# A change to a kernel

A Trainium2 kernel in raw Bass. Each change is traced through the code before it is run; then its result is given, and at the end why.

## The inputs

From the reference program:

~~~python
D_MODEL = 1024
BATCH = 1
SEQ = 512
DEPTH = 2
N_A_LAYERS = DEPTH // 2
N_B_LAYERS = DEPTH - N_A_LAYERS
EPS = 1e-5
N_MOD = 9
D_FF = 2816
FFN_HALF = 0.5
SSM_EXPAND = 2
D_INNER = SSM_EXPAND * D_MODEL
SSM_HEADDIM = 64
SSM_HEADS = D_INNER // SSM_HEADDIM
SSM_GROUPS = 8
SSM_STATE = 128
CONV_WIDTH = 4
CHUNK = 128
CONV_DIM = D_INNER + 2 * SSM_GROUPS * SSM_STATE
IN_PROJ_DIM = D_INNER + CONV_DIM + SSM_HEADS
ATT_HEADS = 16
KV_HEADS = 4
HEAD_DIM = 64
WINDOW = 128
kernel_name = "yoco_mamba2_swa_sink_macaron_adaln"
_drawn_inputs = setup_inputs
def setup_inputs(seed: int = 0) -> dict:
    key = jax.random.key(seed)
    ks = jax.random.split(key, 32)
    f32 = jnp.float32
    nrm = lambda k, shape, s: jax.random.normal(k, shape, f32) * s
    D = D_MODEL
    dt0 = jnp.exp(jax.random.uniform(ks[10], (N_A_LAYERS, SSM_HEADS), f32,
                                     np.log(1e-3), np.log(1e-1)))
    dt_bias = dt0 + jnp.log(-jnp.expm1(-dt0))
    return {
        "x": nrm(ks[0], (BATCH, SEQ, D), 1.0),
        "c": nrm(ks[1], (BATCH, D), 1.0),
        "ffn_norm_w": 1.0 + nrm(ks[2], (DEPTH, 2, D), 0.02),
        "ffn_w_gu": nrm(ks[3], (DEPTH, 2, D, 2 * D_FF), D ** -0.5),
        "ffn_w_down": nrm(ks[4], (DEPTH, 2, D_FF, D), D_FF ** -0.5),
        "mod_w": nrm(ks[5], (DEPTH, D, N_MOD * D), 0.5 * D ** -0.5),
        "mod_b": nrm(ks[6], (DEPTH, N_MOD * D), 0.02),
        "mix_norm_w": 1.0 + nrm(ks[7], (DEPTH, D), 0.02),
        "ssm_w_in": nrm(ks[8], (N_A_LAYERS, D, IN_PROJ_DIM), D ** -0.5),
        "ssm_conv_w": nrm(ks[9], (N_A_LAYERS, CONV_WIDTH, CONV_DIM), CONV_WIDTH ** -0.5),
        "ssm_conv_b": nrm(ks[11], (N_A_LAYERS, CONV_DIM), 0.02),
        "ssm_dt_bias": dt_bias,
        "ssm_a_log": jnp.log(jax.random.uniform(ks[12], (N_A_LAYERS, SSM_HEADS), f32, 1.0, 16.0)),
        "ssm_d": 1.0 + nrm(ks[13], (N_A_LAYERS, SSM_HEADS), 0.1),
        "ssm_norm_w": 1.0 + nrm(ks[14], (N_A_LAYERS, D_INNER), 0.02),
        "ssm_w_out": nrm(ks[15], (N_A_LAYERS, D_INNER, D), D_INNER ** -0.5),
        "kv_norm_w": 1.0 + nrm(ks[16], (D,), 0.02),
        "kv_mod_w": nrm(ks[17], (D, 2 * D), 0.5 * D ** -0.5),
        "kv_mod_b": nrm(ks[18], (2 * D,), 0.02),
        "w_kv": nrm(ks[19], (D, 2 * KV_HEADS * HEAD_DIM), D ** -0.5),
        "b_kv": nrm(ks[20], (2 * KV_HEADS * HEAD_DIM,), 0.02),
        "attn_w_q": nrm(ks[21], (N_B_LAYERS, D, ATT_HEADS * HEAD_DIM), D ** -0.5),
        "attn_b_q": nrm(ks[22], (N_B_LAYERS, ATT_HEADS * HEAD_DIM), 0.02),
        "attn_sinks": nrm(ks[23], (N_B_LAYERS, ATT_HEADS), 0.5),
        "attn_w_o": nrm(ks[24], (N_B_LAYERS, ATT_HEADS * HEAD_DIM, D), (ATT_HEADS * HEAD_DIM) ** -0.5),
        "attn_b_o": nrm(ks[25], (N_B_LAYERS, D), 0.02),
        "final_norm_w": 1.0 + nrm(ks[26], (D,), 0.02),
    }
def setup_inputs(seed=0):
    import zlib
    import numpy as np
    out = dict(_drawn_inputs(seed))
    spreads = {}
    factors = {'ffn_norm_w': 8.0,
     'mix_norm_w': 6.58,
     'ssm_conv_b': 21.217,
     'ssm_d': 200.0,
     'ssm_norm_w': 26.613,
     'kv_norm_w': 21.356,
     'kv_mod_b': 8.0,
     'b_kv': 64.0,
     'attn_b_q': 8.0,
     'attn_sinks': 200.0,
     'attn_b_o': 64.0,
     'final_norm_w': 23.397}
    for name, (base, spread) in spreads.items():
        noise = np.random.default_rng([zlib.crc32(name.encode()), seed]).standard_normal(out[name].shape)
        drawn = base * np.exp(spread * noise) if base else spread * noise
        out[name] = __import__('jax').numpy.asarray(drawn.astype(out[name].dtype))
    for name, factor in factors.items():
        out[name] = (out[name] * factor).astype(out[name].dtype)
    return out
~~~

## The kernel

This version passes the check below. Parts that the changes do not touch are left out, as marked.

~~~python
from contextlib import ExitStack
import concourse.bass as bass
from concourse import mybir
F32 = mybir.dt.float32
F32R = mybir.dt.float32r
ALU = mybir.AluOpType
ACT = mybir.ActivationFunctionType
AX = mybir.AxisListType
P = 128
D = 1024
T = 512
DT = D // P
FF = 2816
FT = FF // P
DIN = 2048
HEADS, GROUPS, HPG, HDIM = 32, 8, 4, 64
NCH = T // P
KV, QH = 4, 16
EPS = 1e-5
MASKED = -3.0e38
RING = 4
ONE = 1
SLAB = 8 * P
GU_SLABS = 2 * FT
DOWN_SPJ = 3
FFN_SLABS = GU_SLABS + DOWN_SPJ * DT
IN_SLABS = 6 * GROUPS
OUT_SLABS = 2 * DT
KV_SLABS = 4
Q_SLABS = DT
O_SLABS = DT
S_FFN0 = 0
S_IN = S_FFN0 + FFN_SLABS
S_OUT = S_IN + IN_SLABS
S_FFN1 = S_OUT + OUT_SLABS
S_KV = S_FFN1 + FFN_SLABS
S_FFN2 = S_KV + KV_SLABS
S_Q = S_FFN2 + FFN_SLABS
S_O = S_Q + Q_SLABS
S_FFN3 = S_O + O_SLABS
SLABS = S_FFN3 + FFN_SLABS
(M_SH1A, M_SC1A, M_G1A, M_SHMA, M_SCMA, M_GMA, M_SH2A, M_SC2A, M_G2A, M_KVSH, M_KVSC,
 M_SH1B, M_SC1B, M_G1B, M_SHMB, M_SCMB, M_GMB, M_SH2B, M_SC2B, M_G2B) = range(20)
NMOD = 20
MOD_FIRST = 2
MOD_GU = GU_SLABS // 8
MOD_DOWN = 4
MOD_FFN = MOD_GU + MOD_DOWN
COLS = {}
# ... lines 50 to 55 left out
NCOLS = _at
SSM_CONV = GROUPS * 4 * 5
NSSM = SSM_CONV + 16 + 16
NROWS_S = 2 * HEADS
NROWS_A = KV * HDIM + QH
def trunk(nc, w_stream, w_mod, w_dt, x_in, cols_in, ssm_cols_in, ssm_rows_in, att_rows_in, out):
    ctx = ExitStack()
    with ctx:
        def sem(name):
            return ctx.enter_context(nc.semaphore(name))
        def sb(stack, name, shape, dt=F32):
            return stack.enter_context(nc.sbuf_tensor(name, shape, dt))
# ... lines 68 to 71 left out
        w_hi_sb = sb(ctx, "w_hi_sb", [P, RING, SLAB], F32R)
        w_lo_sb = sb(ctx, "w_lo_sb", [P, RING, SLAB], F32R)
        tmp = sb(ctx, "tmp", [P, 2, T])
# ... lines 75 to 84 left out
        def col(name):
            return cols[:, COLS[name][0]:COLS[name][1]]
        with ExitStack() as s:
            mod_raw = sb(s, "mod_raw", [P, 2, D])
            mod_acc = sb(s, "mod_acc", [P, D])
            a_hi = sb(s, "a_hi", [P, FT, T], F32R)
            a_lo = sb(s, "a_lo", [P, FT, T], F32R)
        with ExitStack() as s:
            sb(s, "gap0", [P, 3 * D])
# ... lines 94 to 117 left out
                after = sb(r, "after", [P, P])
            ta_hi = sb(s, "ta_hi", [P, HPG, P], F32R)
            ta_lo = sb(s, "ta_lo", [P, HPG, P], F32R)
            el = sb(s, "el", [P, HPG, P])
            ee = sumsq[:, :].rearrange("p (h l) -> p h l", h=HPG)
            gm_t = sb(s, "gm_t", [P, P])
            b_tok = sb(s, "b_tok", [P, P])
            x_pad = sb(s, "x_pad", [P, 2, 2, P])
            x_dec = sb(s, "x_dec", [P, HPG, HDIM])
            state = sb(s, "state", [P, 2, 2, P])
            chunk_dec = sb(s, "chunk_dec", [P, HPG])
        with ExitStack() as s:
            k_all = sb(s, "k_all", [P, 2, T])
            v_all = sb(s, "v_all", [P, NCH, KV * HDIM])
            att_rows = sb(s, "att_rows", [P, NROWS_A])
            with ExitStack() as r:
                sb(r, "gap", [P, 2 * D])
                hkv_hi = sb(r, "hkv_hi", [P, DT, T], F32R)
                hkv_lo = sb(r, "hkv_lo", [P, DT, T], F32R)
            q_all = sb(s, "q_all", [P, DT, T])
            q_cur = sb(s, "q_cur", [P, 2, T])
            k_pad = sb(s, "k_pad", [P, 2, P + T])
            v_pad = sb(s, "v_pad", [P, NCH, 2, P])
            o_hi = sb(s, "o_hi", [P, DT, T], F32R)
            o_lo = sb(s, "o_lo", [P, DT, T], F32R)
            probs = sb(s, "probs", [P, 3, 4, 2 * P])
            probs_t = sb(s, "probs_t", [P, 2, 4, P])
            mask = sb(s, "mask", [P, 2, 2, 2 * P])
            ident_a = sb(s, "ident_a", [P, P])
            bq8 = sb(s, "bq8", [P, DT])
            gb_o = sb(s, "gb_o", [P, DT])
            stat4 = sb(s, "stat4", [P, 3, 6, 4])
        bank = [ctx.enter_context(nc.psum_tensor(f"bank{i}", [P, T], F32)) for i in range(8)]
        raw_loaded = [sem(f"raw_loaded{i}") for i in range(RING)]
        w_hi, w_lo, slab_used = sem("w_hi"), sem("w_lo"), sem("slab_used")
        in_loaded, x_loaded, ssm_loaded, att_loaded = sem("in_loaded"), sem("x_loaded"), sem("ssm_loaded"), sem("att_loaded")
        consts, c_ready = sem("consts"), sem("c_ready")
        mod_loaded = [sem("mod_loaded0"), sem("mod_loaded1")]
        first_loaded = [sem(f"first_loaded{i}") for i in range(8 * MOD_FIRST)]
        first_sq_ready = sem("first_sq_ready")
        mod_step, mod_mm, mod_col = sem("mod_step"), sem("mod_mm"), sem("mod_col")
        col_step = sem("col_step")
        ss_step, sq_ready, x_ready, stat_done, rs_step = (
            sem("ss_step"), sem("sq_ready"), sem("x_ready"), sem("stat_done"), sem("rs_step"))
        t_ready, h_hi_ready, h_lo_ready = sem("t_ready"), sem("h_hi_ready"), sem("h_lo_ready")
        silu_done, a_ready, a_hi_ready, a_lo_ready = (
            sem("silu_done"), sem("a_ready"), sem("a_hi_ready"), sem("a_lo_ready"))
        out_ready, out_stored = sem("out_ready"), sem("out_stored")
        block = ctx.enter_context(nc.Block())
        def load_slab(sp, n, slot):
            sp.wait_ge(w_lo, n - RING + 1)
            sp.dma_start(raw[:, slot, :], w_stream[n]).then_inc(raw_loaded[slot], 16)
        def prep_hi(act, b4, l, width=SLAB):
            s = l % RING
            act.wait_ge(raw_loaded[s], 16 * (b4 + l // RING) + 16)
            act.wait_ge(slab_used, 4 * b4 + l + 1)
            nc.scalar.activation(w_hi_sb[:, s, 0:width], raw[:, s, 0:width], ACT.Copy).then_inc(w_hi, 1)
        def prep_lo(dve, b4, l, width=SLAB):
            s = l % RING
            dve.wait_ge(w_hi, 4 * b4 + l + 1)
            nc.vector.tensor_tensor(w_lo_sb[:, s, 0:width], raw[:, s, 0:width], w_hi_sb[:, s, 0:width],
                                    ALU.subtract).then_inc(w_lo, 1)
        def product3(ps, s_hi, s_lo, m_hi, m_lo, start, stop):
            nc.tensor.matmul(ps, s_hi, m_hi, start=start, stop=False)
            nc.tensor.matmul(ps, s_hi, m_lo, start=False, stop=False)
            return nc.tensor.matmul(ps, s_lo, m_hi, start=False, stop=stop)
        def use_slab(pe, b4, l, ps, m_hi, m_lo, k0=0, tiles=8, ktiles=8, ready=None):
            s = l % RING
            pe.wait_ge(w_lo, 4 * b4 + l + 1)
            for k in range(tiles):
                if ready is not None:
                    ready(k0 + k)
                w = slice(k * P, (k + 1) * P)
                mm = product3(ps, w_hi_sb[:, s, w], w_lo_sb[:, s, w], m_hi[:, k0 + k, :], m_lo[:, k0 + k, :],
                              k0 + k == 0, k0 + k == ktiles - 1)
            mm.then_inc(slab_used, 1)
        def use_pair(pe, b4, l, banks, m_hi, m_lo, ready=None):
            for k in range(8):
                if ready is not None:
                    ready(k)
                w = slice(k * P, (k + 1) * P)
                for q in range(2):
                    s = (l + q) % RING
                    if k == 0:
                        pe.wait_ge(w_lo, 4 * b4 + l + q + 1)
                    mm = product3(banks[q][:, :], w_hi_sb[:, s, w], w_lo_sb[:, s, w], m_hi[:, k, :], m_lo[:, k, :],
                                  k == 0, k == 7)
                    if k == 7:
                        mm.then_inc(slab_used, 1)
        def mod_block(dve, v, k, first=False):
            if first:
                dve.wait_ge(first_loaded[8 * v + k], 16)
                w = first_mod[:, 8 * v + k, :]
            else:
                dve.wait_ge(mod_loaded[k % 2], 16 * (4 * (v - MOD_FIRST) + k // 2) + 16)
                w = mod_raw[:, k % 2, :]
            if k == 0:
                if not first or v > 0:
                    dve.wait_ge(mod_mm, v)
                nc.vector.tensor_scalar(mod_acc[:, :], w, c_act[:, 0:1], None, ALU.mult).then_inc(mod_step, 1)
            else:
                dve.wait_ge(mod_step, 8 * v + k)
                nc.vector.scalar_tensor_tensor(mod_acc[:, :], w, c_act[:, k:k + 1], mod_acc[:, :],
                                               ALU.mult, ALU.add).then_inc(mod_step, 1)
        def mod_sum(pe, v, first=False):
            pe.wait_ge(mod_step, 8 * v + 8)
            if not first:
                pe.wait_ge(mod_col, v)
            for j in range(DT):
                mm = nc.tensor.matmul(bank[7][:, j:j + 1], mod_acc[:, j * P:(j + 1) * P], ones[:, 0:1],
                                      start=True, stop=True)
            mm.then_inc(mod_mm, 1)
        def mod_collect(dve, v):
            dve.wait_ge(mod_mm, v + 1)
            b = cols[:, COLS["modb"][0]:COLS["modb"][1]].rearrange("p (v j) -> p v j", j=DT)
            nc.vector.tensor_tensor(mod[:, v, :], bank[7][:, 0:DT], b[:, v, :], ALU.add).then_inc(mod_col, 1)
        def load_mod(sp, m, slot, first=False):
            if not first:
                sp.wait_ge(mod_step, m - 1)
            sp.dma_start(mod_raw[:, slot, :], w_mod[m]).then_inc(mod_loaded[slot], 16)
        def square(act, st, j):
            nc.scalar.activation(tmp[:, 0, :], x[:, j, :], ACT.Square).then_inc(sq_ready, 1)
        def clear_sum(dve):
            nc.vector.memset(sumsq[:, :], 0.0)
            nc.vector.memset(tmp[:, 0, :], 0.0).then_inc(ss_step, 1)
        def add_square(dve, st, j):
            dve.wait_ge(sq_ready, ONE + 8 * (st - 1) + j)
            dve.wait_ge(ss_step, 9 * (st - 1) + j + 1)
            nc.vector.tensor_tensor(sumsq[:, :], sumsq[:, :], tmp[:, 0, :], ALU.add).then_inc(ss_step, 1)
        def stat_tensor(pe, st):
            pe.wait_ge(ss_step, 9 * st)
            nc.tensor.matmul(bank[6][:, :], ones[:, :], sumsq[:, :], start=True, stop=False)
            pe.wait_ge(sq_ready, ONE + 8 * st)
            nc.tensor.matmul(bank[6][:, :], ones[:, :], tmp[:, 0, :], start=False, stop=True).then_inc(stat_done, 1)
        def rstd_scalar(act, st):
            nc.scalar.activation(spare[:, 10 + st:11 + st], eps[:, 0:1], ACT.Ln)
            act.wait_ge(stat_done, st + 1)
            nc.scalar.activation(rstd[:, :], bank[6][:, :], ACT.Ln, bias=eps[:, 0:1], scale=1.0 / D).then_inc(rs_step, 1)
            act.wait_ge(rs_step, 2 * st + 1)
            nc.scalar.activation(rstd[:, :], rstd[:, :], ACT.Exp, scale=-0.5).then_inc(rs_step, 1)
        def columns_vector(dve, count, sc, w):
            nc.vector.scalar_tensor_tensor(scale_col[:, :], mod[:, sc, :], 1.0, w, ALU.add, ALU.mult).then_inc(col_step, 1)
            dve.wait_ge(col_step, count)
        def norm_vector(dve, st, hs, sh, hi, lo):
            def rest(j):
                dve.wait_ge(h_hi_ready, 8 * hs + j + 1)
                nc.vector.scalar_tensor_tensor(lo[:, j, :], tmp[:, j % 2, :], mod[:, sh, j:j + 1], hi[:, j, :],
                                               ALU.add, ALU.subtract).then_inc(h_lo_ready, 1)
            dve.wait_ge(rs_step, 2 * st + 2)
            for j in range(DT):
                if 8 * hs + j > 1:
                    dve.wait_ge(h_lo_ready, 8 * hs + j - 1)
                nc.vector.scalar_tensor_tensor(tmp[:, j % 2, :], x[:, j, :], scale_col[:, j:j + 1], rstd[:, :],
                                               ALU.mult, ALU.mult).then_inc(t_ready, 1)
                if j:
                    rest(j - 1)
            rest(DT - 1)
        def norm_scalar(act, hs, sh, hi):
            for j in range(DT):
                act.wait_ge(t_ready, 8 * hs + j + 1)
                nc.scalar.activation(hi[:, j, :], tmp[:, j % 2, :], ACT.Identity, bias=mod[:, sh, j:j + 1],
                                     ).then_inc(h_hi_ready, 1)
        def project_turns(eng, body, last, turn):
            turns = DT // body
            if not last:
                with eng.Fori(0, turns) as i:
                    turn(i, False)
            else:
                with eng.Fori(0, turns - 1) as i:
                    turn(i, False)
                turn(turns - 1, True)
        def widths(l, spj):
            return 6 * P if spj == DOWN_SPJ and l % spj == spj - 1 else SLAB
        def project_tensor(pe, n0, ktiles, spj, body, m_hi, m_lo, ready, st, last=False, mod0=None):
            def turn(i, _):
                b4 = n0 // 4 + i * (body * spj // RING)
                for jj in range(body):
                    if spj == 1:
                        pe.wait_ge(x_ready, 8 * (st - 1) + body * i + jj - 1)
                    for s in range(spj):
                        if mod0 is not None and jj % 2 == 1 and s == spj - 1:
                            mod_sum(pe, mod0 + 2 * i + jj // 2)
                        use_slab(pe, b4, jj * spj + s, bank[4 + jj % 2][:, :], m_hi, m_lo, 8 * s,
                                 min(8, ktiles - 8 * s), ktiles, ready if jj == 0 else None)
            project_turns(pe, body, last, turn)
            stat_tensor(pe, st)
        def project_scalar(act, n0, spj, body, st, last=False):
            def turn(i, end):
                b4 = n0 // 4 + i * (body * spj // RING)
                for jj in range(body):
                    for s in range(spj):
                        l = jj * spj + s + 2
                        if not end or l < body * spj:
                            prep_hi(act, b4, l, widths(l, spj))
                    j = body * i + jj
                    act.wait_ge(x_ready, 8 * (st - 1) + j + 1)
                    square(act, st, j)
            project_turns(act, body, last, turn)
        def project_vector(dve, n0, spj, body, gate, st, last=False, mod0=None):
            clear_sum(dve)
            def turn(i, end):
                b4 = n0 // 4 + i * (body * spj // RING)
                for jj in range(body):
                    v = None if mod0 is None else mod0 + 2 * i + jj // 2
                    at = 5 * (jj % 2)
                    for s in range(spj):
                        if v is not None:
                            mod_block(dve, v, at + s)
                        l = jj * spj + s + 2
                        if not end or l < body * spj:
                            prep_lo(dve, b4, l, widths(l, spj))
                    if v is not None:
                        for k in range(at + spj, 8 if jj % 2 else 5):
                            mod_block(dve, v, k)
                        if jj % 2 == 1:
                            mod_collect(dve, v)
                    j = body * i + jj
                    add_square(dve, st, j)
                    dve.wait_ge(slab_used, RING + 4 * b4 + (jj + 1) * spj)
                    nc.vector.scalar_tensor_tensor(x[:, j, :], bank[4 + jj % 2][:, :], gate(j), x[:, j, :],
                                                   ALU.mult, ALU.add).then_inc(x_ready, 1)
            project_turns(dve, body, last, turn)
            if mod0 is not None:
                dve.wait_ge(mod_col, mod0 + MOD_DOWN)
        def ffn_turns(eng, mod0, turn):
            turns = FT // 2
            if mod0 is None:
                with eng.Fori(0, turns) as i:
                    turn(i, None, 0)
            else:
                with eng.Fori(0, MOD_GU) as v:
                    for part in range(2):
                        turn(2 * v + part, mod0 + v, part)
                turn(turns - 1, None, 0)
        def down_mod(mod0):
            return None if mod0 is None else mod0 + MOD_GU
        def ffn_tensor(pe, k, n0, hs, st, mod0=None, last=False):
            def turn(i, v, part):
                b4 = n0 // 4 + i
                for u in range(2):
                    use_pair(pe, b4, 2 * u, bank[2 * u:2 * u + 2], h_hi, h_lo,
                             (lambda j: pe.wait_ge(h_lo_ready, 8 * hs + j + 1)) if u == 0 else None)
                if part == 1:
                    mod_sum(pe, v)
            ffn_turns(pe, mod0, turn)
            project_tensor(pe, n0 + GU_SLABS, FT, DOWN_SPJ, 4, a_hi, a_lo,
                           lambda f: pe.wait_ge(a_lo_ready, ONE + FT * k + f + 1), st, last, down_mod(mod0))
        def ffn_scalar(act, k, n0, st, mod0=None, last=False):
            def turn(i, v, part):
                b4 = n0 // 4 + i
                for u in range(2):
                    f = 2 * i + u
                    prep_hi(act, b4, 2 * u + 2)
                    prep_hi(act, b4, 2 * u + 3)
                    act.wait_ge(slab_used, RING + 4 * b4 + 2 * u + 1)
                    act.wait_ge(a_ready, ONE + FT * k + f)
                    nc.scalar.activation(tmp[:, 0, :], bank[2 * u][:, :], ACT.Silu).then_inc(silu_done, 1)
                    act.wait_ge(a_ready, ONE + FT * k + f + 1)
                    nc.scalar.activation(a_hi[:, f, :], tmp[:, 1, :], ACT.Copy).then_inc(a_hi_ready, 1)
            ffn_turns(act, mod0, turn)
            project_scalar(act, n0 + GU_SLABS, DOWN_SPJ, 4, st, last)
        def ffn_vector(dve, k, n0, g, st, mod0, cols_before, last=False):
            def turn(i, v, part):
                b4 = n0 // 4 + i
                for u in range(2):
                    f = 2 * i + u
                    for q in range(2):
                        if v is not None:
                            mod_block(dve, v, 4 * part + 2 * u + q)
                        prep_lo(dve, b4, 2 * u + 2 + q)
                    dve.wait_ge(silu_done, FT * k + f + 1)
                    dve.wait_ge(slab_used, RING + 4 * b4 + 2 * u + 2)
                    dve.wait_ge(a_lo_ready, ONE + FT * k + f)
                    nc.vector.tensor_tensor(tmp[:, 1, :], tmp[:, 0, :], bank[2 * u + 1][:, :],
                                            ALU.mult).then_inc(a_ready, 1)
                    dve.wait_ge(a_hi_ready, FT * k + f + 1)
                    nc.vector.tensor_tensor(a_lo[:, f, :], tmp[:, 1, :], a_hi[:, f, :],
                                            ALU.subtract).then_inc(a_lo_ready, 1)
                if part == 1:
                    mod_collect(dve, v)
            ffn_turns(dve, mod0, turn)
            dve.wait_ge(mod_col, g + 1)
            nc.vector.tensor_scalar(gate_col[:, :], mod[:, g, :], 0.5, None, ALU.mult).then_inc(col_step, 1)
            dve.wait_ge(col_step, cols_before + 1)
            project_vector(dve, n0 + GU_SLABS, DOWN_SPJ, 4, lambda j: gate_col[:, bass.ds(j, 1)], st, last,
                           down_mod(mod0))
        wdt_split, dtp_done, soft_act, soft_dve, dec_done = (
            sem("wdt_split"), sem("dtp_done"), sem("soft_act"), sem("soft_dve"), sem("dec_done"))
        ssm_consts = sem("ssm_consts")
        z_read, conv_init, conv_step = sem("z_read"), sem("conv_init"), sem("conv_step")
        silu_x, silu_z = sem("silu_x"), sem("silu_z")
        ta_ready, turned, seg_ready, sum_ready = sem("ta_ready"), sem("turned"), sem("seg_ready"), sem("sum_ready")
        el_ready, ee_ready = sem("el_ready"), sem("ee_ready")
        cd_ready = sem("cd_ready")
        g_ready, mixed, y_done, st_done, state_ready = (
            sem("g_ready"), sem("mixed"), sem("y_done"), sem("st_done"), sem("state_ready"))
        gate_step, gsq_ready, gstat_done, grs_step = (
            sem("gate_step"), sem("gsq_ready"), sem("gstat_done"), sem("grs_step"))
        yn_ready, y_hi_ready, y_lo_ready = sem("yn_ready"), sem("y_hi_ready"), sem("y_lo_ready")
        cb = bank[4][:, 3 * P:4 * P]
        chunk = [slice(c * P, (c + 1) * P) for c in range(NCH)]
        def scan_a_tensor(pe, g, pp, c):
            if c == 0:
# ... lines 421 to 425 left out
            pe.wait_ge(ta_ready, 4 * g + c + 1)
            for n, (tri, ready) in enumerate(((after_r, seg_ready), (ones_r, sum_ready))):
                for part in (ta_hi, ta_lo):
                    mm = nc.tensor.matmul(bank[5 + n][:, :], tri[:, :], part[:, :, :].rearrange("p h l -> p (h l)"),
                                          start=(part is ta_hi), stop=(part is ta_lo))
                mm.then_inc(ready, 1)
        def scan_b_tensor(pe, g, c):
            pe.wait_ge(mixed, 4 * g + c + 1)
            if c:
                pe.wait_ge(state_ready, 3 * g + c)
            for pair in range(2):
                ps = bank[2 + pair][:, chunk[c]]
                for r in range(2):
                    mm = nc.tensor.matmul(ps, x_pad[:, r, pair, :], el[:, 2 * pair + r, :],
                                          start=(r == 0), stop=(c == 0 and r == 1))
                if c:
                    for r in range(2):
                        mm = nc.tensor.matmul(ps, state[:, r, pair, :], ee[:, 2 * pair + r, :],
                                              start=False, stop=(r == 1))
            mm.then_inc(y_done, 1)
            if c < NCH - 1:
                nc.tensor.matmul(bank[7][:, 0:HPG * HDIM], b_tok[:, :], x_dec[:, :, :].rearrange("p h d -> p (h d)"),
                                 start=True, stop=True).then_inc(st_done, 1)
        def ssm_tensor(pe):
            n4 = S_IN // 4
            ready = lambda j: pe.wait_ge(h_lo_ready, 8 * 1 + j + 1)
            use_pair(pe, n4, 0, bank[0:2], h_hi, h_lo, ready)
            pe.wait_ge(wdt_split, 2)
            for k in range(DT):
                mm = product3(bank[4][0:HEADS, :], wdt_hi[:, k, :], wdt_lo[:, k, :], h_hi[:, k, :], h_lo[:, k, :],
                              k == 0, k == DT - 1)
            mm.then_inc(dtp_done, 1)
            use_slab(pe, n4, 2, bank[2][:, :], h_hi, h_lo)
            pe.wait_ge(soft_act, 1)
            pe.wait_ge(ssm_consts, 6)
            for c in range(NCH):
                mm = nc.tensor.transpose(bank[5][:, c * HEADS:(c + 1) * HEADS], rstd[0:HEADS, chunk[c]],
                                         ident[0:HEADS, 0:HEADS])
            mm.then_inc(dtp_done, 1)
            use_slab(pe, n4, 3, bank[3][:, :], h_hi, h_lo)
            pe.wait_ge(soft_dve, SOFT_A + 1)
            nc.tensor.matmul(bank[5][:, 0:NCH * HEADS], after[:, :], a_tok[:, :, :].rearrange("p c h -> p (c h)"),
                             start=True, stop=True).then_inc(dec_done, 1)
            def group(i, pp, last=False):
                g = 2 * i + pp
                b4 = n4 + 1 + 3 * i
                def slab(s):
                    if s < 2:
                        pe.wait_ge(conv_step, 3 * (4 * g + 3 + s))
                    elif s < 4:
                        pe.wait_ge(z_read, 2 * g + s - 1)
                    else:
                        pe.wait_ge(conv_step, 3 * (4 * g + 1 + s))
                    use_slab(pe, b4, 6 * pp + s, bank[s % 2][:, :], h_hi, h_lo)
# ... lines 480 to 482 left out
                for c in range(NCH):
                    if c and not last:
                        slab(c + 1)
                    if c in (1, 2) and last:
                        pe.wait_ge(z_read, 2 * g + c)
                        pe.wait_ge(y_lo_ready, ONE + 8)
                        use_slab(pe, b4, 6 * pp + c + 1, bank[c - 1][:, :], y_hi, y_lo, 0, 8, 16)
                    scan_b_tensor(pe, g, c)
# ... lines 491 to 494 left out
                for t in range(2):
                    pe.wait_ge(gsq_ready, 2 * g + t + 1)
                    mm = nc.tensor.matmul(bank[7][:, :], ones[:, :], zs[:, t, :], start=(t == 0), stop=(t == 1))
                mm.then_inc(gstat_done, 1)
            with pe.Fori(0, GROUPS // 2 - 1) as i:
                group(i, 0)
# ... lines 501 to 503 left out
            def turn(i, first):
                for part in range(1 if first else 0, 2):
                    for jj in range(2):
                        if part == 0:
                            pe.wait_ge(x_ready, 8 + 2 * i - 1 + jj)
                        use_slab(pe, S_OUT // 4 + i, 2 * part + jj, bank[jj][:, :], y_hi, y_lo, 8 * part, 8, 16,
                                 (lambda f: pe.wait_ge(y_lo_ready, ONE + f + 1)) if first else None)
            turn(0, True)
            with pe.Fori(1, DT // 2) as i:
                turn(i, False)
            stat_tensor(pe, 2)
        SOFT_A = 17
        def conv_cols(g, t, tap):
            v = ssm_cols[:, 0:SSM_CONV].rearrange("p (g t k) -> p g t k", g=GROUPS, t=4)
            return v[:, g, t, tap:tap + 1]
        def conv_tile(pp, t):
            return xs[:, pp, t, :] if t < 2 else bc[:, pp, t - 2, :]
        def conv_scalar(act, g, pp, t, used, ps):
            act.wait_ge(slab_used, used)
            nc.scalar.activation(conv_tile(pp, t), ps, ACT.Identity, bias=conv_cols(g, t, 4),
                                 scale=conv_cols(g, t, 3)).then_inc(conv_init, 1)
        def conv_vector(dve, g, pp, t, ps):
            y = conv_tile(pp, t)
            dve.wait_ge(conv_init, 4 * g + t + 1)
            for back in range(1, 4):
                if back > 1:
                    dve.wait_ge(conv_step, 3 * (4 * g + t) + back - 1)
                nc.vector.scalar_tensor_tensor(y[:, back:], ps[:, 0:T - back], conv_cols(g, t, 3 - back),
                                               y[:, back:], ALU.mult, ALU.add).then_inc(conv_step, 1)
        def silu_tiles(act, g, pp, tiles):
            for t in tiles:
                act.wait_ge(conv_step, 3 * (4 * g + t + 1))
                nc.scalar.activation(conv_tile(pp, t), conv_tile(pp, t), ACT.Silu).then_inc(silu_x, 1)
        def ssm_scalar(act):
            n4 = S_IN // 4
# ... lines 539 to 560 left out
            def group(i, pp, last=False):
# ... lines 562 to 564 left out
                def z_copy(t):
                    act.wait_ge(slab_used, used + t + 1)
                    if t == 0:
                        act.wait_ge(gstat_done, ONE + g)
                    nc.scalar.activation(zs[:, t, :], bank[t][:, :], ACT.Copy).then_inc(z_read, 1)
                def scan(c):
                    act.wait_ge(seg_ready, 4 * g + c + 1)
                    nc.scalar.activation(el[:, :, :].rearrange("p h l -> p (h l)"), bank[5][:, :],
                                         ACT.Exp).then_inc(el_ready, 1)
                    act.wait_ge(sum_ready, 4 * g + c + 1)
                    nc.scalar.activation(sumsq[:, :], bank[6][:, :],
                                         ACT.Exp).then_inc(ee_ready, 1)
# ... lines 577 to 588 left out
                for t in range(2):
                    act.wait_ge(z_read, 2 * g + t + 1)
                    nc.scalar.activation(zs[:, t, :], zs[:, t, :], ACT.Silu).then_inc(silu_z, 1)
                if not last:
                    silu_tiles(act, g + 1, 1 - pp, range(2))
                for t in range(2):
                    act.wait_ge(gate_step, 4 * g + 2 * t + 2)
                    nc.scalar.activation(zs[:, t, :], tmp[:, t, :], ACT.Square).then_inc(gsq_ready, 1)
                if not last:
                    conv_scalar(act, g + 1, 1 - pp, 3, used + 6, bank[1][:, :])
                    silu_tiles(act, g + 1, 1 - pp, range(2, 4))
                act.wait_ge(gstat_done, ONE + g + 1)
                nc.scalar.activation(rstd[:, :], bank[7][:, :], ACT.Ln, bias=eps[:, 0:1],
                                     scale=1.0 / (2 * P)).then_inc(grs_step, 1)
                act.wait_ge(grs_step, 2 * g + 1)
                nc.scalar.activation(rstd[:, :], rstd[:, :], ACT.Exp, scale=-0.5).then_inc(grs_step, 1)
                for t in range(2):
                    act.wait_ge(yn_ready, 2 * g + t + 1)
                    nc.scalar.activation(y_hi[:, 2 * g + t, :], tmp[:, t, :], ACT.Copy).then_inc(y_hi_ready, 1)
            with act.Fori(0, GROUPS // 2 - 1) as i:
                group(i, 0)
# ... lines 610 to 612 left out
            def turn(i, first):
                b4 = S_OUT // 4 + i
                if not first:
                    prep_hi(act, b4, 2)
                    prep_hi(act, b4, 3)
                for jj in range(2):
                    prep_hi(act, b4, 4 + jj)
                    act.wait_ge(x_ready, 8 + 2 * i + jj + 1)
                    square(act, 2, 2 * i + jj)
# ... lines 622 to 624 left out
        def ssm_vector(dve):
# ... lines 626 to 628 left out
            def link(ins):
                step[0] += 1
                ins.then_inc(soft_dve, 1)
                dve.wait_ge(soft_dve, step[0])
# ... lines 633 to 671 left out
            def by_head(tok, c, g):
                return tok[:, c, :].rearrange("p (g h) -> p g h", h=HPG)[:, g, :]
            def decays(g, c):
                u = upto[:, :].unsqueeze(1).broadcast_to([P, HPG, P])
                for ta, tok in ((ta_hi, a_hi_tok), (ta_lo, a_lo_tok)):
                    a = by_head(tok, c, g).unsqueeze(2).broadcast_to([P, HPG, P])
                    op = nc.vector.tensor_tensor(ta[:, :, :], u, a, ALU.mult)
                op.then_inc(ta_ready, 1)
            def group(i, pp, last=False):
# ... lines 681 to 733 left out
                dve.wait_ge(silu_z, 2 * g + 2)
                dve.wait_ge(y_lo_ready, ONE + 2 * g)
                for t in range(2):
                    nc.vector.scalar_tensor_tensor(tmp[:, t, :], xs[:, pp, t, :],
                                                   ssm_cols[:, bass.ds(2 * g + (SSM_CONV + t), 1)],
                                                   bank[2 + t][:, :], ALU.mult, ALU.add).then_inc(gate_step, 1)
                    dve.wait_ge(gate_step, 4 * g + 2 * t + 1)
                    nc.vector.tensor_tensor(tmp[:, t, :], tmp[:, t, :], zs[:, t, :], ALU.mult).then_inc(gate_step, 1)
                if not last:
                    conv_vector(dve, g + 1, 1 - pp, 3, bank[1])
# ... lines 744 to 759 left out
            group(GROUPS // 2 - 1, 1, last=True)
            dve.wait_ge(y_lo_ready, ONE + 16)
            clear_sum(dve)
            def turn(i, first):
                b4 = S_OUT // 4 + i
                if not first:
                    prep_lo(dve, b4, 2)
                    prep_lo(dve, b4, 3)
                for jj in range(2):
                    j = 2 * i + jj
                    prep_lo(dve, b4, 4 + jj)
                    add_square(dve, 2, j)
                    dve.wait_ge(slab_used, RING + 4 * b4 + 3 + jj)
                    nc.vector.scalar_tensor_tensor(x[:, j, :], bank[jj][:, :], mod[:, M_GMA, bass.ds(j, 1)], x[:, j, :],
                                                   ALU.mult, ALU.add).then_inc(x_ready, 1)
# ... lines 775 to 778 left out
        def kv_tensor(pe):
            n4 = S_KV // 4
            ready = lambda j: pe.wait_ge(h_lo_ready, 8 * 3 + j + 1)
            use_pair(pe, n4, 0, bank[0:2], hkv_hi, hkv_lo, ready)
            for l in range(2, 4):
                pe.wait_ge(w_lo, 4 * n4 + l + 1)
                for c in range(NCH):
                    for k in range(DT):
                        w = slice(k * P, (k + 1) * P)
                        mm = product3(bank[l][:, chunk[c]], hkv_hi[:, k, chunk[c]], hkv_lo[:, k, chunk[c]],
                                      w_hi_sb[:, l, w], w_lo_sb[:, l, w], k == 0, k == DT - 1)
                mm.then_inc(slab_used, 1)
        def kv_scalar(act):
            n4 = S_KV // 4
            prep_hi(act, n4, 2)
            prep_hi(act, n4, 3)
            norm_scalar(act, 4, M_SH1B, h_hi)
            for l in range(2):
                act.wait_ge(slab_used, RING + S_KV + l + 1)
                b = COLS["b_k"][0] + l
                nc.scalar.activation(k_all[:, l, :], bank[l][:, :], ACT.Identity, bias=cols[:, b:b + 1]).then_inc(k_ready, 1)
            prep_hi(act, n4, 4)
            prep_hi(act, n4, 5)
        def kv_vector(dve):
# ... lines 803 to 810 left out
            for l in range(2, 4):
                dve.wait_ge(slab_used, RING + S_KV + l + 1)
                o = slice((l - 2) * P, (l - 1) * P)
                nc.vector.tensor_tensor(v_all[:, :, o], bank[l][:, :].rearrange("p (c d) -> p c d", c=NCH),
# ... lines 815 to 821 left out
        def att_tensor(pe):
            ready = lambda j: pe.wait_ge(h_lo_ready, 8 * 5 + j + 1)
            with pe.Fori(0, 2) as i:
                pe.wait_ge(q_ready, ONE + 4 * i)
                use_pair(pe, S_Q // 4 + i, 0, bank[0:2], h_hi, h_lo, ready)
                use_pair(pe, S_Q // 4 + i, 2, bank[2:4], h_hi, h_lo)
            pe.wait_ge(att_consts, 6)
            def scores(kt, n):
# ... lines 830 to 833 left out
                if half == 0:
                    pe.wait_ge(q_cur_ready, 4 * kt + tt + 1)
                pe.wait_ge(masked, ONE + 2 * (u - 1 if n > 1 else 8 * kt))
                for ab in range(2):
                    for b in range(2):
                        q0 = (2 * half + b) * P
                        mm = nc.tensor.matmul(bank[2 * half + ab][:, b * 2 * P:(b + 1) * 2 * P],
                                              q_cur[:, tt % 2, q0:q0 + P], k_pad[:, ab, q0:q0 + 2 * P],
                                              start=True, stop=True)
                    mm.then_inc(scored, 1)
            def turn(kt, n):
                half = n % 2
                pe.wait_ge(normed, 8 * kt + n + 1)
                for ab in range(2):
                    for b in range(2):
                        for part in range(2):
                            if half == 0 and b == 0 and part == 0:
                                continue
                            mm = nc.tensor.transpose(bank[4 + ab][:, (2 * b + part) * P:(2 * b + part + 1) * P],
                                                     probs[:, n % 3, 2 * ab + b, part * P:(part + 1) * P], ident_a[:, :])
                    mm.then_inc(probs_turned, 1)
            def values(kt, n):
                tt, half = n // 2, n % 2
# ... lines 857 to 860 left out
                if half == 0:
                    pe.wait_ge(o_lo_ready, ONE + 4 * kt + max(tt - 1, 0))
                for b in range(2):
                    blk = 2 * half + b
                    parts = [(ab, part) for part in range(2) for ab in range(2) if blk + part > 0]
                    for m, (ab, part) in enumerate(parts):
                        mm = nc.tensor.matmul(bank[6 + tt % 2][:, blk * P:(blk + 1) * P], v_pad[:, blk - 1 + part, ab, :],
                                              probs_t[:, ab, 2 * b + part, :], start=(m == 0), stop=(m == len(parts) - 1))
                mm.then_inc(o_done, 1)
            with pe.Fori(0, 2) as kt:
                for n in range(3):
                    scores(kt, n)
                for n in range(8):
# ... lines 874 to 876 left out
                    values(kt, n)
            project_tensor(pe, S_O, 8, 1, 4, o_hi, o_lo, lambda f: pe.wait_ge(o_lo_ready, ONE + f + 1), 5)
        def att_scalar(act):
            act.wait_ge(bq_ready, 1)
            with act.Fori(0, 2) as i:
                for u in range(2):
                    prep_hi(act, S_Q // 4 + i, 2 * u + 2)
                    prep_hi(act, S_Q // 4 + i, 2 * u + 3)
                    for t in range(2 * u, 2 * u + 2):
                        act.wait_ge(slab_used, RING + S_Q + 4 * i + t + 1)
                        nc.scalar.activation(q_all[:, 4 * i + t, :], bank[t][:, :], ACT.Identity,
                                             bias=bq8[:, bass.ds(4 * i + t, 1)], scale=HDIM ** -0.5).then_inc(q_ready, 1)
            act.wait_ge(q_ready, ONE + 8)
            def copy_q(kt, tt):
                if tt >= 2:
                    act.wait_ge(scored, ONE + 2 * (8 * kt + 2 * tt - 2))
                else:
                    act.wait_ge(scored, ONE + 16 * kt)
                nc.scalar.activation(q_cur[:, tt % 2, :], q_all[:, 4 * kt + tt, :], ACT.Copy).then_inc(q_cur_ready, 1)
            def exponentials(kt, n):
                u = 8 * kt + n
                st = stat4[:, n % 3, :, :]
                act.wait_ge(max_step, 4 * u + 4)
                for m in range(4):
                    nc.scalar.activation(probs[:, n % 3, m, :], probs[:, n % 3, m, :], ACT.Exp, bias=st[:, 1, m:m + 1],
                                         accum_out=st[:, 3, m:m + 1]).then_inc(exp_ready, 1)
                nc.scalar.activation(st[:, 2, :], st[:, 2, :], ACT.Exp).then_inc(sink_exp, 1)
            def turned(kt, n):
                lo = P if n % 2 == 0 else 0
                for ab in range(2):
                    act.wait_ge(probs_turned, 2 * (8 * kt + n) + ab + 1)
                    nc.scalar.activation(probs_t[:, ab, :, :].rearrange("p n q -> p (n q)")[:, lo:],
                                         bank[4 + ab][:, lo:], ACT.Copy).then_inc(pt_ready, 1)
            def output_hi(kt, tt):
                act.wait_ge(o_done, ONE + 8 * kt + 2 * tt + 2)
                nc.scalar.activation(o_hi[:, 4 * kt + tt, :], bank[6 + tt % 2][:, :], ACT.Copy).then_inc(o_hi_ready, 1)
            with act.Fori(0, 2) as kt:
# ... lines 914 to 927 left out
        def att_vector(dve):
# ... lines 929 to 941 left out
            def pads(kt):
                for ab in range(2):
                    half = slice(ab * HDIM, (ab + 1) * HDIM)
                    nc.vector.tensor_copy(k_pad[half, ab, P:], k_all[half, kt, :]).then_inc(pad_ready, 1)
                dve.wait_ge(o_done, ONE + 8 * kt)
                v = v_all[:, :, :].rearrange("p c (k d) -> p c k d", k=2)
                for ab in range(2):
                    half = slice(ab * HDIM, (ab + 1) * HDIM)
                    op = nc.vector.tensor_copy(v_pad[:, :, ab, half], v[:, :, kt, half])
                op.then_inc(pad_ready, 1)
            def mask_and_max(kt, n):
# ... lines 953 to 957 left out
                for ab in range(2):
                    dve.wait_ge(scored, ONE + 2 * u + ab + 1)
                    nc.vector.tensor_tensor(probs[:, n % 3, 2 * ab:2 * ab + 2, :],
                                            bank[2 * half + ab][:, :].rearrange("p (b k) -> p b k", b=2),
                                            mask[:, half, :, :], ALU.add).then_inc(masked, 1)
                dve.wait_ge(masked, ONE + 2 * u + 2)
                nc.vector.tensor_reduce(st[:, 0, :], probs[:, n % 3, :, :], AX.X, ALU.max).then_inc(max_step, 1)
                dve.wait_ge(max_step, 4 * u + 1)
# ... lines 966 to 985 left out
            def output_lo(kt, tt):
                dve.wait_ge(o_hi_ready, 4 * kt + tt + 1)
                nc.vector.tensor_tensor(o_lo[:, 4 * kt + tt, :], bank[6 + tt % 2][:, :], o_hi[:, 4 * kt + tt, :],
                                        ALU.subtract).then_inc(o_lo_ready, 1)
# ... lines 990 to 1007 left out
        def _(sp):
# ... lines 1009 to 1020 left out
                def gu_turn(i, blocks):
                    for u in range(2):
                        for q in range(2):
                            if blocks:
                                load_mod(sp, 4 * i + (m0 + 2 * u + q), q)
                            load_slab(sp, 4 * i + (n0 + 2 * u + q), (n0 + 2 * u + q) % RING)
# ... lines 1027 to 1029 left out
                def down_turn(i, last):
                    for jj in range(4):
                        for q in range(3 if jj % 2 else 5):
                            k = 8 * (jj // 2) + 5 * (jj % 2) + q
                            if not last or k < 14:
                                load_mod(sp, 16 * i + (m0 + 8 * MOD_GU + k), k % 2)
                            if q < DOWN_SPJ:
                                l = n0 + GU_SLABS + DOWN_SPJ * jj + q
                                load_slab(sp, 4 * DOWN_SPJ * i + l, l % RING)
                for i in range(2):
                    down_turn(i, i == 1)
            def slabs(n0, n1):
                whole = (n1 - n0) // RING
                with sp.Fori(0, whole) as i:
                    for q in range(RING):
                        load_slab(sp, 4 * i + (n0 + q), (n0 + q) % RING)
                for n in range(n0 + whole * RING, n1):
                    load_slab(sp, n, n % RING)
            slabs_and_mods(6, 8 * mods0 + 2)
            sp.wait_ge(slab_used, RING + S_IN)
            sp.dma_start(ssm_cols[:, :], ssm_cols_in).then_inc(ssm_loaded, 16)
            sp.dma_start(wdt[:, :, :].rearrange("p k h -> p (k h)"), w_dt).then_inc(ssm_loaded, 16)
            sp.dma_start(ssm_rows[:, :], ssm_rows_in.partition_broadcast(P)).then_inc(ssm_loaded, 16)
            slabs(S_IN + 6, S_FFN1 + 6)
            sp.wait_ge(slab_used, RING + S_FFN1)
            for m in range(2):
                load_mod(sp, 8 * mods1 + m, m)
# ... lines 1057 to 1065 left out
        def _(pool):
            nc.gpsimd.memset(ones[:, :], 1.0).then_inc(slab_used, RING)
            nc.gpsimd.memset(eps[:, :], EPS).then_inc(consts, 1)
            for n, starts_at_one in enumerate((sq_ready, a_ready, a_lo_ready, y_lo_ready, gstat_done, q_ready, scored, masked,
                                               o_done, o_lo_ready)):
                nc.gpsimd.memset(spare[:, n:n + 1], 0.0).then_inc(starts_at_one, 1)
            pool.wait_ge(slab_used, RING + S_IN)
            pool.wait_ge(a_lo_ready, ONE + FT)
            for m, fill in ((after, 0.0), (upto, 1.0), (ident, 0.0)):
                nc.gpsimd.memset(m[:, :], fill).then_inc(ssm_consts, 1)
# ... lines 1076 to 1080 left out
            nc.gpsimd.affine_select(out=ident[:, :], in_=ident[:, :], compare_op=ALU.not_equal, fill=1.0, base=0,
                                    pattern=[[-1, P]], channel_multiplier=1).then_inc(ssm_consts, 1)
            pool.wait_ge(slab_used, RING + S_Q)
            nc.gpsimd.memset(mask[:, :, :, :], 0.0).then_inc(att_consts, 1)
            nc.gpsimd.memset(ident_a[:, :], 0.0).then_inc(att_consts, 1)
# ... lines 1086 to 1099 left out
        def _(act):
            act.wait_ge(in_loaded, 16)
            nc.scalar.activation(c_act[:, :], col("c"), ACT.Silu).then_inc(c_ready, 1)
            act.wait_ge(x_loaded, 16)
            for j in range(DT):
# ... lines 1105 to 1165 left out
        def _(pe):
            pe.wait_ge(slab_used, RING)
            for j in range(DT):
                pe.wait_ge(first_sq_ready, j + 1)
                mm = nc.tensor.matmul(bank[6][:, :], ones[:, :], first_sq[:, j, :], start=(j == 0), stop=(j == DT - 1))
            mm.then_inc(stat_done, 1)
            mod_sum(pe, 0, first=True)
            mod_sum(pe, 1)
# ... lines 1174 to 1182 left out
    def tiles(w):
        kt, nt = w.shape[0] // P, w.shape[1] // P
        return np.ascontiguousarray(w.reshape(kt, P, nt, P).transpose(2, 1, 0, 3)).reshape(nt, P, kt * P)
    def cut(w, per):
        n, _, width = w.shape
        full = np.zeros((n, P, per * SLAB), w.dtype)
        full[:, :, :width] = w
        return full.reshape(n, P, per, SLAB).transpose(0, 2, 1, 3).reshape(n * per, P, SLAB)
    def ffn(layer, half):
        gu = i["ffn_w_gu"][layer, half]
        pairs = np.stack([tiles(gu[:, :FF]), tiles(gu[:, FF:])], 1).reshape(GU_SLABS, P, SLAB)
        return [pairs, cut(tiles(i["ffn_w_down"][layer, half]), DOWN_SPJ)]
    def columns(v):
        return v.reshape(-1, P).T
    w_in = i["ssm_w_in"][0]
    z, xbc = tiles(w_in[:, :DIN]), tiles(w_in[:, DIN:DIN + DIN + 2 * GROUPS * P])
    def group_order(t, g):
        return [t[2 * g], t[2 * g + 1], t[16 + g], t[24 + g]]
# ... lines 1201 to 1228 left out
def kernel(**inputs):
    import numpy as np
    import concourse.bacc as bacc
    from concourse.bass_utils import run_bass_kernel_spmd
    arrays = lay_out({k: np.asarray(v) for k, v in inputs.items()})
    nc = bacc.Bacc("TRN2", target_bir_lowering=False, num_devices=1)
    args = [nc.dram_tensor(n, a.shape, mybir.dt.from_np(a.dtype), kind="ExternalInput").ap() for n, a in arrays.items()]
    out = nc.dram_tensor("trunk_out", (P, DT, T), F32, kind="ExternalOutput").ap()
    trunk(nc, *args, out)
    r = run_bass_kernel_spmd(nc, [arrays], core_ids=[0])
    got = r.results[0]["trunk_out"]
    return got.transpose(2, 1, 0).reshape(1, T, D)
~~~

## The check

Each version is built for the chip and then run in the instruction-level simulator with its race detector on. The run must end, and the outputs must be finite and agree with the reference within bounds. A version can fail by a data race, a semaphore race, a deadlock, NaN or inf, wrong values, a read of memory that it has not written, or a refusal by the build. The simulator fills memory that was never written with NaN and refuses most reads of bytes that still belong to an earlier tile.

## Change 1, to the kernel above

~~~diff
--- before.py
+++ after.py
@@ -191,19 +191,21 @@
                 mm = product3(ps, w_hi_sb[:, s, w], w_lo_sb[:, s, w], m_hi[:, k0 + k, :], m_lo[:, k0 + k, :],
                               k0 + k == 0, k0 + k == ktiles - 1)
             mm.then_inc(slab_used, 1)
-        def use_pair(pe, b4, l, banks, m_hi, m_lo, ready=None):
-            for k in range(8):
-                if ready is not None:
-                    ready(k)
-                w = slice(k * P, (k + 1) * P)
-                for q in range(2):
-                    s = (l + q) % RING
-                    if k == 0:
-                        pe.wait_ge(w_lo, 4 * b4 + l + q + 1)
-                    mm = product3(banks[q][:, :], w_hi_sb[:, s, w], w_lo_sb[:, s, w], m_hi[:, k, :], m_lo[:, k, :],
-                                  k == 0, k == 7)
-                    if k == 7:
-                        mm.then_inc(slab_used, 1)
+        def use_pair(pe, b4, l, banks, m_hi, m_lo, ready=None, parts=1):
+            for part in range(parts):
+                t = slice(part * (T // parts), (part + 1) * (T // parts))
+                for k in range(8):
+                    if ready is not None and part == 0:
+                        ready(k)
+                    w = slice(k * P, (k + 1) * P)
+                    for q in range(2):
+                        s = (l + q) % RING
+                        if k == 0 and part == 0:
+                            pe.wait_ge(w_lo, 4 * b4 + l + q + 1)
+                        mm = product3(banks[q][:, t], w_hi_sb[:, s, w], w_lo_sb[:, s, w], m_hi[:, k, t], m_lo[:, k, t],
+                                      k == 0, k == 7)
+                        if k == 7 and part == parts - 1:
+                            mm.then_inc(slab_used, 1)
         def mod_block(dve, v, k, first=False):
             if first:
                 dve.wait_ge(first_loaded[8 * v + k], 16)
@@ -356,7 +358,7 @@
                 b4 = n0 // 4 + i
                 for u in range(2):
                     use_pair(pe, b4, 2 * u, bank[2 * u:2 * u + 2], h_hi, h_lo,
-                             (lambda j: pe.wait_ge(h_lo_ready, 8 * hs + j + 1)) if u == 0 else None)
+                             (lambda j: pe.wait_ge(h_lo_ready, 8 * hs + j + 1)) if u == 0 else None, 2)
                 if part == 1:
                     mod_sum(pe, v)
             ffn_turns(pe, mod0, turn)
~~~

### Trace

1. The diff, hunk by hunk.
- Hunk 1 gives `use_pair` a `parts` argument and an outer loop over column slices `t` of width `T // parts`. It touches `banks[q][:, t]`, `m_hi[:, k, t]`, `m_lo[:, k, t]`, `w_hi_sb`, `w_lo_sb`, the waits `ready(k)` and `w_lo` (now only in part 0), and the `slab_used` increment (now only in the last part).
- Hunk 2 passes `parts=2` from `ffn_tensor`: banks 0 and 1 for u = 0, banks 2 and 3 for u = 1, with `h_hi` and `h_lo`.

2. The other callers. `ssm_tensor`, `kv_tensor` and `att_tensor` call `use_pair` without `parts`. Then `t = slice(0, 512)`, and part 0 is both first and last. The waits, matmuls and increments match the old ones, and `m_hi[:, k, 0:512]` is the whole row. Nothing changes for these three.

3. Argument position. The signature is `(pe, b4, l, banks, m_hi, m_lo, ready, parts)`. The call passes `pe, b4, 2 * u, bank[...], h_hi, h_lo`, then the conditional expression `(lambda ...) if u == 0 else None`, then `2`. The `2` lands in `parts`. The loop variable `part` inside `use_pair` is local, so `if part == 1: mod_sum(pe, v)` in `turn` still reads the argument of `turn`.

4. Shapes and legality. T = 512 gives t = 0:256 and t = 256:512. Each output is `[128, 256]` fp32, at bytes 0 to 1023 or 1024 to 2047 of a 2 KiB bank, so it stays inside one bank. The stationary operand is still `[128, 128]` float32r. The moving operand is `[128, 256]` float32r, contiguous, and starts at element 0 or 256 of row k, which is a multiple of 4 bytes. A column slice of this kind already builds in `kv_tensor`, where `product3(bank[l][:, chunk[c]], ...)` writes 128 of the 512 columns from float32r operands. The allocation of `h_hi` and `h_lo` is left out; `norm_vector` writes `lo[:, j, :]` from `tmp[:, j % 2, :]`, which is T wide. No memory is added.

5. Written bits, one call with u = 0. Does the second `start=True` in a bank destroy the first half?
- Part 0, k = 0, q = 0: the first matmul of `product3` has `start=True` on `bank[0][:, 0:256]`. The Trainium skill, "PSUM — Partial Sum Buffer", states that such a matmul clears the written bits over the whole bank on the quadrants it writes, and leaves the data. It sets the bits of columns 0:256, and the next two matmuls add.
- Part 0, k = 0, q = 1: the same on `bank[1]`, a different bank, so bank 0 keeps its bits.
- Part 0, k = 1 to 7: each bank takes three more adds per k, 24 matmuls in all per bank, and `stop` comes at k = 7.
- Part 1, k = 0, q = 0: `start=True` on `bank[0][:, 256:512]` clears the bits of columns 0:256 as well. That page warns about two groups open at once in one bank, where the first group's next matmul would overwrite its partial sum. Here the first group ended at part 0, k = 7, and no later matmul in the call addresses columns 0:256. The finished sum stays as data.
- Part 1, k = 1 to 7: adds onto columns 256:512, whose bits the start matmul set.
Both halves hold full sums over eight k tiles, because `part` is the outer loop.

6. Values. Each output column depends only on the same column of `m_hi` and `m_lo`. The order of k and of the three products per column is as before, so the gate and up products equal the old ones. The next call on the same bank opens with `start=True` again and inherits nothing.

7. Counts of `slab_used`. The old call gave one increment per q at k = 7, two per call. The new call gives one per q at k = 7 of part 1, also two. For k = 0 (first FFN), n0 = 0 and the preset RING = 4: turn i = 0 ends u = 0 at 5 and 6, and u = 1 at 7 and 8. Turn 5 runs from 25 to 28. Turn 10 ends at 48, which is RING + GU_SLABS. The reader waits `RING + 4 * b4 + 2 * u + 1` and `+ 2` give 5 and 6 for i = 0, u = 0, and 47 and 48 for i = 10, u = 1. All counts agree.

8. Readers of the banks. Can ScalarE read bank 0 while its second half is being written? It waits `act.wait_ge(slab_used, RING + 4 * b4 + 2 * u + 1)`, met by the q = 0 increment at part 1, k = 7, the last matmul into `bank[2 * u]`. The Trainium skill, "TensorE: Matmul & The Clock Gate", states that matmuls start and end in program order, so all 48 writes to that bank are complete. The three matmuls that follow write `bank[2 * u + 1]`, another bank. VectorE waits for `+ 2`, the last matmul into `bank[2 * u + 1]`. Each read covers `[:, :]`, and both halves are written by then.

9. Weight slots. Part 1 reads `w_hi_sb[:, s, w]` and `w_lo_sb[:, s, w]` a second time. Can they be overwritten between the parts? Slab 4 reuses slot 0: `prep_hi(act, b4, l)` waits `slab_used >= 4 * b4 + l + 1`, which is 5 for slab 4. The value 5 arrives at part 1, k = 7, q = 0, the last read of slot 0. `prep_lo` follows through `w_hi >= 5`. Slab 5 needs 6, the last read of slot 1. The slots hold through both parts.

10. Waits kept only in part 0. `ready(k)` for k = 0 to 7 waits `h_lo_ready >= 8 * hs + j + 1`, and each such increment covers a whole row of `h_lo`; `rest(j)` waited on `h_hi_ready` first. TensorE passes all eight waits in part 0 before part 1 is issued, so part 1 reads written rows. The `w_lo` waits at k = 0 of part 0 cover both slots in the same way.

11. Overwriting a bank in the next turn. The first write to `bank[0]` in turn i + 1 follows `pe.wait_ge(w_lo, 4 * b4 + l + q + 1)`, for i + 1 = 1 the value 5. The Silu of turn 0, u = 0, reads bank 0. VectorE issues `prep_lo` of slab 4 in turn 0, u = 1, after `dve.wait_ge(silu_done, 1)` and `dve.wait_ge(a_hi_ready, 1)` of u = 0. The second implies `a_ready`, raised by the multiply that reads bank 1. Both reads finish before `w_lo` reaches 5, and the wait still stands ahead of the first matmul.

12. Deadlock and neighbours. The increments keep their place as the last matmuls of the call, and no wait was added or raised. `mod_sum` writes `bank[7]` after the pairs, untouched. The loop bodies under `Fori` grow from 96 to 192 pair matmuls per turn, and from 192 to 384 in the two-turn body; the Trainium skill does not say that a body length is refused. The call sites of `ffn_tensor` are left out.

13. Weighing. The riskiest new access is the `start=True` matmul on `banks[q][:, 256:512]` beside a finished first half. It is closed by `for part in range(parts):` standing outside the k loop, and the reads are closed by `if k == 7 and part == parts - 1:`. No race, count error or illegal operand was found. The remaining risk is a builder or simulator check on the two groups in one bank. The version should pass.

Verdict before the run: it passes the check (chance of passing: 93 in 100).

### Result

The version passed the check. It also gave the right result on a Trainium2 chip.

## Why change 1 passed

A near version failed with a data race:

~~~text
PsumBankConflict: PSUM bank conflict (core 0): Activation READ(bank0) and the earlier PE WRITE(bank0) both use PSUM bank 0, partitions 0-31, and nothing orders them: the earlier instruction is PE instruction #87 and engine Activation is only synchronized with PE instructions through #69.
Prior Instruction I-6643 :  PE Matmult out=[dt.float32@bank0_set+256:[[512, 128], [1, 256]]] in=[dt.float32r@h_hi_set+1280:[[4096, 128], [1, 256]], dt.float32r@w_lo_sb_set+256:[[4096, 128], [1, 128]]] start_tensor_calc=False stop_tensor_calc=False tile_size=(128, 128) tile_position=(0, 0) 
[cut]
~~~

From that version to this one:

~~~diff
--- before.py
+++ after.py
@@ -161,6 +161,6 @@
             sem("ss_step"), sem("sq_ready"), sem("x_ready"), sem("stat_done"), sem("rs_step"))
         t_ready, h_hi_ready, h_lo_ready = sem("t_ready"), sem("h_hi_ready"), sem("h_lo_ready")
-        gate_half, silu_done, a_ready, a_hi_ready, a_lo_ready = (
-            sem("gate_half"), sem("silu_done"), sem("a_ready"), sem("a_hi_ready"), sem("a_lo_ready"))
+        silu_done, a_ready, a_hi_ready, a_lo_ready = (
+            sem("silu_done"), sem("a_ready"), sem("a_hi_ready"), sem("a_lo_ready"))
         out_ready, out_stored = sem("out_ready"), sem("out_stored")
         block = ctx.enter_context(nc.Block())
@@ -207,6 +207,4 @@
                         if k == 7 and part == parts - 1:
                             mm.then_inc(slab_used, 1)
-                        elif k == 7 and q == 0:
-                            mm.then_inc(gate_half, 1)
         def mod_block(dve, v, k, first=False):
             if first:
@@ -374,9 +372,7 @@
                     prep_hi(act, b4, 2 * u + 2)
                     prep_hi(act, b4, 2 * u + 3)
-                    act.wait_ge(gate_half, FT * k + f + 1)
+                    act.wait_ge(slab_used, RING + 4 * b4 + 2 * u + 1)
                     act.wait_ge(a_ready, ONE + FT * k + f)
-                    nc.scalar.activation(tmp[:, 0, 0:T // 2], bank[2 * u][:, 0:T // 2], ACT.Silu)
-                    act.wait_ge(slab_used, RING + 4 * b4 + 2 * u + 1)
-                    nc.scalar.activation(tmp[:, 0, T // 2:T], bank[2 * u][:, T // 2:T], ACT.Silu).then_inc(silu_done, 1)
+                    nc.scalar.activation(tmp[:, 0, :], bank[2 * u][:, :], ACT.Silu).then_inc(silu_done, 1)
                     act.wait_ge(a_ready, ONE + FT * k + f + 1)
                     nc.scalar.activation(a_hi[:, f, :], tmp[:, 1, :], ACT.Copy).then_inc(a_hi_ready, 1)
~~~

The split puts two accumulation groups in one bank, columns 0:256 and 256:512. The sums hold because `for part in range(parts):` stands outside the k loop. The second `start=True` clears the written bits of the finished half but not its data, and no later matmul of the call addresses those columns.

The easiest place to break is the read of the bank. The line `if k == 7 and part == parts - 1:` raises `slab_used` only at the last matmul into each bank, and the Silu waits on `act.wait_ge(slab_used, RING + 4 * b4 + 2 * u + 1)`.

The near version raised `gate_half` at k = 7, q = 0 of part 0 and ran the Silu on `bank[2 * u][:, 0:T // 2]` while part 1 still wrote the other half. Its message names an Activation read of `bank0` and a PE matmul into `bank0_set+256`, 256 columns wide, with PE instruction #87 beyond the synchronized #69.

The rule comes from the Trainium skill, "PSUM — Partial Sum Buffer", and the message agrees: two engines on one bank and quadrant collide even at disjoint columns. By that page the near version could raise a collision error on a chip; no chip run of it is shown. This version ran correctly on one.

The trace in hindsight. Step 8 decided it: the increment for q = 0 sits on the last of the 48 matmuls into `bank[2 * u]`, and the three that follow write the other bank. Step 5 closed the written-bit risk.



Step 4 inferred the shape of `h_hi` and `h_lo` from their writers, since their allocation is left out; the message shows `h_hi` as float32r with a row of 4096 elements, 8 × 512. Step 12 noted the left-out call sites. The pass settles the doubts of steps 12 and 13: neither the bodies of 192 and 384 pair matmuls nor the two groups in one bank were refused.

To carry over. When a matmul output is split into column parts of one PSUM bank, check that each part's accumulation ends before the next part's `start=True`. Check also that every reader on another engine waits for the last matmul into the whole bank, not only into the columns it reads, or that the later matmuls into that bank wait for the reader.
